# A change to a kernel

A Trainium2 kernel in raw Bass. Each change is traced through the code before it is run; then its result is given, and at the end why.

## The inputs

From the reference program:

~~~python
D_MODEL = 1024
BATCH = 1
SEQ = 512
DEPTH = 1
RET_HEADS = 4
RET_DK = 128
RET_DV = 128
RET_WIDTH = RET_HEADS * RET_DV
RET_CHUNK = 128
ROPE_BASE = 10000.0
DIFF_HEADS = 4
DIFF_DK = 64
DIFF_DV = 128
DIFF_WIDTH = DIFF_HEADS * DIFF_DV
Q_BLOCK = 128
MIX_WIDTH = RET_WIDTH + DIFF_WIDTH
COL_SIZES = (RET_HEADS * RET_DK, RET_HEADS * RET_DK, RET_WIDTH, RET_WIDTH,
             DIFF_HEADS * 2 * DIFF_DK, DIFF_HEADS * 2 * DIFF_DK, DIFF_WIDTH)
IN_COLS = sum(COL_SIZES)
COL_SPLITS = tuple(int(s) for s in np.cumsum(COL_SIZES)[:-1])
PEER_HEADS = 8
PEER_N_KEYS = 128
PEER_N_EXPERTS = PEER_N_KEYS * PEER_N_KEYS
PEER_D_QUERY = 256
PEER_D_HALF = PEER_D_QUERY // 2
PEER_TOPK = 16
PEER_TOKEN_CHUNK = 128
DEEPNORM_ALPHA = (2.0 * DEPTH) ** 0.25
DEEPNORM_BETA = (8.0 * DEPTH) ** -0.25
LN_EPS = 1e-5
kernel_name = "hymba_retnet_diffattn_peer_deepnorm"
_drawn_inputs = setup_inputs
def setup_inputs(seed: int = 0) -> dict:
    key = jax.random.key(seed)
    ks = jax.random.split(key, 24)
    nrm = lambda k, shape, s: jax.random.normal(k, shape, jnp.float32) * s
    L = DEPTH
    beta = DEEPNORM_BETA
    col_scale = jnp.concatenate([
        jnp.full((COL_SIZES[0] + COL_SIZES[1],), 1.0),
        jnp.full((COL_SIZES[2],), beta),
        jnp.full((COL_SIZES[3] + COL_SIZES[4] + COL_SIZES[5],), 1.0),
        jnp.full((COL_SIZES[6],), beta),
    ]).astype(jnp.float32)
    w_in = nrm(ks[1], (L, D_MODEL, IN_COLS), D_MODEL ** -0.5) * col_scale
    return {
        "x": nrm(ks[0], (BATCH, SEQ, D_MODEL), 1.0),
        "w_in": w_in,
        "ret_gn_g": 1.0 + nrm(ks[2], (L, RET_WIDTH), 0.02),
        "ret_gn_b": nrm(ks[3], (L, RET_WIDTH), 0.02),
        "diff_lambda_q1": nrm(ks[4], (L, DIFF_DK), 0.1),
        "diff_lambda_k1": nrm(ks[5], (L, DIFF_DK), 0.1),
        "diff_lambda_q2": nrm(ks[6], (L, DIFF_DK), 0.1),
        "diff_lambda_k2": nrm(ks[7], (L, DIFF_DK), 0.1),
        "diff_subln_g": 1.0 + nrm(ks[8], (L, DIFF_WIDTH), 0.02),
        "w_out": nrm(ks[9], (L, MIX_WIDTH, D_MODEL), MIX_WIDTH ** -0.5 * beta),
        "ln1_g": 1.0 + nrm(ks[10], (L, D_MODEL), 0.02),
        "ln1_b": nrm(ks[11], (L, D_MODEL), 0.02),
        "peer_w_query": nrm(ks[12], (L, D_MODEL, PEER_HEADS * PEER_D_QUERY), D_MODEL ** -0.5),
        "peer_sub_keys": nrm(ks[13], (L, PEER_HEADS, 2, PEER_N_KEYS, PEER_D_HALF), PEER_D_HALF ** -0.5),
        "peer_u": nrm(ks[14], (L, PEER_N_EXPERTS, D_MODEL), D_MODEL ** -0.5),
        "peer_v": nrm(ks[15], (L, PEER_N_EXPERTS, D_MODEL), beta),
        "ln2_g": 1.0 + nrm(ks[16], (L, D_MODEL), 0.02),
        "ln2_b": nrm(ks[17], (L, D_MODEL), 0.02),
    }
def setup_inputs(seed=0):
    import zlib
    import numpy as np
    out = dict(_drawn_inputs(seed))
    spreads = {}
    factors = {'ret_gn_g': 3.17, 'ret_gn_b': 3.066, 'diff_subln_g': 2.763, 'ln2_g': 2.856, 'ln2_b': 2.874}
    for name, (base, spread) in spreads.items():
        noise = np.random.default_rng([zlib.crc32(name.encode()), seed]).standard_normal(out[name].shape)
        drawn = base * np.exp(spread * noise) if base else spread * noise
        out[name] = __import__('jax').numpy.asarray(drawn.astype(out[name].dtype))
    for name, factor in factors.items():
        out[name] = (out[name] * factor).astype(out[name].dtype)
    return out
~~~

## The kernel

This version passes the check below. Parts that the changes do not touch are left out, as marked.

~~~python
import concourse.bass as bass
from concourse import mybir
from contextlib import ExitStack
fp32 = mybir.dt.float32
i32 = mybir.dt.int32
u32 = mybir.dt.uint32
ALU = mybir.AluOpType
ACT = mybir.ActivationFunctionType
AX = mybir.AxisListType
P = 128
S = 512
D = 1024
KD = D // P
NB = S // P
H = 4
HW = 512
DK = 64
HC = 16
PH = 8
TOPK = 16
E = PH * TOPK
ALPHA = 2.0 ** 0.25
LAMBDA_INIT = 0.8 - 0.6
EPS = 1e-5
LOWEST = -3.0e38
MASKED = -1.0e30
WAVES = [[0], [1, 2, 3]]
NW = 2
NW0 = 4
RING = 16
HALF = 4
HALVES = E // HALF
FIRST_V = 20
PE_GROUPS = list(range(12))
DVE_GROUPS = [j for j in range(HALVES) if j not in PE_GROUPS]
A_QUAD, B_QUAD, C_QUAD, D_QUAD = range(4)
WHERE = {}
for k in range(HALVES):
    WHERE["U", k] = (A_QUAD, B_QUAD)[k % 2] if k < FIRST_V else (D_QUAD, B_QUAD)[k % 2]
for j in PE_GROUPS:
    WHERE["V", j] = (C_QUAD, A_QUAD)[j % 2]
for j in DVE_GROUPS:
    WHERE["V", j] = (D_QUAD, B_QUAD)[j % 2] if j < 22 else (A_QUAD, B_QUAD)[j % 2]
LATER = "V0 U20 V1 U21 V2 U22 V3 U23 V4 U24 U25 V5 U26 U27 V6 U28 U29 U30 V7 U31 V8 V12 V9 V13 V14 V15 V16 V10 V17 V18 V11"
ROWS = ([("U", k) for k in range(FIRST_V)] + [(row[0], int(row[1:])) for row in LATER.split()]
        + [("V", k) for k in range(19, HALVES)])
AT = {row: p for p, row in enumerate(ROWS)}
WIDE_FROM = FIRST_V
QUAD_AT = [WHERE[row] for row in ROWS]
NF = (NB - 1) * E
NS = 18
EARLY, LATE = 6, 14
FG = 4
ND = 6
QUARTER = E // 4
RQ, RK, RV, RG, DQ, DKK, DV = range(7)
WIN, WOUT, WQ = 7, 2, 4
PER_WAVE = WIN + WOUT + WQ
ORDER = [[RQ, DQ, DKK, RK, RV, DV, RG], [RQ, RK, RV, RG, DQ, DKK, DV]]
PIECES = 4
W_SLOTS = [0, 1, 2, 3, 0, 1, 2, 3, 0, 1, 2, 0, 1] + [i % NW for i in range(PER_WAVE)]
def proj_fills():
    out = []
    for w, blocks in enumerate(WAVES):
        for g in ORDER[w]:
            if g in (DQ, DKK):
                out += [(w, g, h, "act") for h in (range(H) if w else [None])]
            else:
                out += [(w, g, b, "dve" if g in (RQ, RK, RG) else "act") for b in blocks]
    return out
FILLS = proj_fills()
def takes(n, who):
    return sum(f[3] == who for f in FILLS[:n])
def rots(n):
    return sum(f[1] in (RQ, RK) for f in FILLS[:n])
def gates(n):
    return sum(f[1] == RG for f in FILLS[:n])
def fill_of(w, g):
    return [n for n, f in enumerate(FILLS) if f[:2] == (w, g)][-1]
WEIGH_AT = [None, (2, 1), (3, 1)]
OUT, TURN, ROW = "out", "turn", "row"
BESIDE = {1: [[(ROW, 0)], [(ROW, 1)], [(ROW, 2)], [(ROW, 3)], [(ROW, 4)]],
          2: [[(OUT, 0)], [(OUT, 1)], [(ROW, 5)], [(TURN, 1), (ROW, 6)], [(ROW, 7)]],
          3: [[(OUT, 0)], [(OUT, 1)], [(ROW, 8)], [(TURN, 2), (ROW, 9)], [(ROW, 10)]]}
BEFORE_QUERY = 11
BESIDE_HEAD = {1: 5, 2: 5, 3: 4}
AFTER_NORM = {1: 4, 2: 3, 3: 11}
def tiles_before(b):
    return b * (b + 1) // 2
def ring_slots(p):
    return range(QUAD_AT[p] * HALF, (QUAD_AT[p] + 1) * HALF)
def used(p):
    return QUAD_AT[:p + 1].count(QUAD_AT[p])
def landed(p):
    return 16 * used(p)
def uses_of(quad):
    return QUAD_AT.count(quad)
WEIGH = [(0, 2), (2, 3), (3, 4)]
def weighed_by(j):
    return [n for n, (lo, hi) in enumerate(WEIGH) if lo <= j * HALF // QUARTER < hi][0] + 1
def slot_of(table, e):
    p = AT[table, e // HALF]
    return ring_slots(p)[e % HALF], used(p)
def build(nc, x, xT, w_in, ret_gn_g, ret_gn_b, lq1, lk1, lq2, lk2, subln_g, w_out, ln1_g, ln1_b,
          w_query, keysT, uv, ln2_g, ln2_b, decay, rope, ident_in, mask_in, decay_far, out):
    ctx = ExitStack()
    with ctx:
        def sb(name, shape, dt=fp32):
            return ctx.enter_context(nc.sbuf_tensor(name, shape, dt))
        def sem(name):
            return ctx.enter_context(nc.semaphore(name))
        arena = sb("arena", [P, NS * 2 * D])
        fused = [arena[:, i * 2 * D:(i + 1) * 2 * D] for i in range(NS)]
        def part(at, n, pattern=None, **sizes):
            piece = arena[:, at:at + n]
            return piece.rearrange(pattern, **sizes) if pattern else piece
        K = 2 * D
        wide = part(0, K)
        dv = part(K, K, "p (b n) -> p b n", b=NB)
        qT = part(2 * K, 1536, "p (h t) -> p h t", h=H)
        rp = part(2 * K + 1536, 512, "p (c b n) -> p c b n", c=2, b=NB)
        dqT = part(3 * K, 1536, "p (h t) -> p h t", h=H)
        swish = part(3 * K + 1536, 1536, "p (i n) -> p i n", i=3)
        work = part(3 * K + 3072, D)
        dec = part(5 * K, D, "p (c n) -> p c n", c=2)
        gn = part(5 * K + D, 1536, "p (i n) -> p i n", i=3)
        attn = part(6 * K + 512, 1536)
        keys = part(7 * K, K, "p (c n) -> p c n", c=HC)
        wt = part(8 * K, 4 * K, "p (i k n) -> p i k n", i=NW, k=KD)
        first_T = part(12 * K, D, "p (k t) -> p k t", k=KD)
        rest_T = part(12 * K + D, 3 * D, "p (k t) -> p k t", k=KD)
        wts = ([wt[:, i, :, :] for i in range(NW)]
               + [part((14 + 2 * i) * K, 2 * K, "p (k n) -> p k n", k=KD) for i in range(NW0 - NW)])
        probs = attn[:, 0:2 * HW].rearrange("p (c n) -> p c n", c=2)
        aT = attn[:, 2 * HW:3 * HW]
        qq = attn[:, :].rearrange("p (i t) -> p i t", i=4)
        sT = wide[:, :].rearrange("p (j n) -> p j n", j=NB)
        mixT = wide[:, 0:D].rearrange("p (k t) -> p k t", k=KD)
        xs = sb("xs", [P, NB, D])
        kT = sb("kT", [P, H, S])
        rv = sb("rv", [P, NB, HW])
        kT_flat = kT[:].rearrange("p h n -> p (h n)")
        rv_flat = rv[:].rearrange("p b n -> p (b n)")
        ring = ([part(14 * K + r * D, D) for r in range(8)]
                + [kT_flat[:, 0:D], kT_flat[:, D:2 * D], rv_flat[:, 0:D], rv_flat[:, D:2 * D]]
                + [part(2 * K, D), part(2 * K + D, D), part(5 * K, D), part(D, D)])
        dkT = sb("dkT", [P, H, S])
        lng = sb("lng", [P, 2, D])
        ident = sb("ident", [P, P])
        mask = sb("mask", [P, P])
        best_v = sb("best_v", [P, 4, TOPK])
        best_i = sb("best_i", [P, 4, TOPK], u32)
        cand = sb("cand", [P, 4 * TOPK * TOPK])
        top_v = sb("top_v", [P, 2, TOPK])
        top_p = sb("top_p", [P, 2 * TOPK], u32)
        pos_u = sb("pos_u", [P, 2, 2 * TOPK], u32)
        sel = sb("sel", [P, 2, 2 * TOPK])
        iota_i = sb("iota_i", [P, TOPK], i32)
        iota_f = sb("iota_f", [P, TOPK])
        idx = sb("idx", [P, NB * E], i32)
        gate = sb("gate", [P, NB * E])
        fdiag = sb("fdiag", [P, ND, P])
        hid = sb("hid", [P, NB * E])
        st = sb("st", [P, 4, 6])
        mv = sb("mv", [P, 4, 2])
        rstd = sb("rstd", [P, 4])
        lnr = sb("lnr", [P, 2 * NB])
        root = sb("root", [P, 2, 4])
        smax = sb("smax", [P, 2 * H])
        nmax = sb("nmax", [P, 2 * H])
        zsum = sb("zsum", [P, 2 * H])
        rz = sb("rz", [P, 2 * H])
        ssq = sb("ssq", [P, 4])
        lam_in = swish[:, 1, 0:4 * DK].rearrange("p (i n) -> p i n", i=4)
        lam = sb("lam", [P, 4])
        gsum = sb("gsum", [P, PH])
        scores = {0: wide[:], 1: rv[:].rearrange("p b n -> p (b n)"), 2: kT[:].rearrange("p h n -> p (h n)"),
                  3: dkT[:].rearrange("p h n -> p (h n)")}
        W = ctx.enter_context(nc.psum_tensor("W", [P, 4, HW], fp32))
        X = ctx.enter_context(nc.psum_tensor("X", [P, D], fp32))
        ACC = ctx.enter_context(nc.psum_tensor("ACC", [P, D], fp32))
        def act_T(ks, lo, hi):
            return first_T[:, ks, lo:hi] if lo < P else rest_T[:, ks, lo - P:hi - P]
        X_BANKS = [X[:, half * HW:(half + 1) * HW] for half in range(2)]
        ACC2 = W[:, 2:4, :].rearrange("p a n -> p (a n)")
        def sum_of(b):
            return ACC2 if b % 2 else ACC[:]
        def out_banks(ph):
            return [W[:, 2 * ph + half, :] for half in range(2)]
        w_landed = [sem(f"w_landed{i}") for i in range(NW0)]
        first_landed = [sem(f"first_landed{i}") for i in range(PIECES)]
        xT_landed = sem("xT_landed")
        xT_rest_landed = sem("xT_rest_landed")
        x_landed = sem("x_landed")
        x_rest_landed = sem("x_rest_landed")
        rope_landed = sem("rope_landed")
        tabs_landed = sem("tabs_landed")
        lam_landed = sem("lam_landed")
# ... lines 199 to 201 left out
        row_landed = [sem(f"row_landed{i}") for i in range(RING)]
        pair_landed = [sem(f"pair_landed{i}") for i in range(NS)]
        stored = sem("stored")
        proj_ready = sem("proj_ready")
# ... lines 206 to 213 left out
        x1_turned = sem("x1_turned")
        query_ready = sem("query_ready")
        keys_scored = sem("keys_scored")
        proj_taken_act = sem("proj_taken_act")
# ... lines 218 to 224 left out
        query_taken = sem("query_taken")
# ... lines 226 to 242 left out
        experts_ready = sem("experts_ready")
        slot_used = [sem(f"slot_used{i}") for i in range(RING)]
        weights_ready = sem("weights_ready")
        pair_dotted = sem("pair_dotted")
# ... lines 247 to 255 left out
        def wslot(w, i):
            n = w * PER_WAVE + i
            slot = W_SLOTS[n]
            return slot, 16 * sum(W_SLOTS[m] == slot for m in range(1, n + 1))
        @block.sync
        def _(sp):
            def wait_used(w, i):
                if i < WIN:
                    sp.wait_ge(proj_ready, fill_of(w, ORDER[w][i]) + 1)
                elif i < WIN + WOUT:
                    sp.wait_ge(mixer_ready, 2 * WAVES[w][-1] + i - WIN + 1)
                else:
                    s = i - WIN - WOUT
                    sp.wait_ge(query_ready, (4 + 4 * (s + 1)) if w else s + 1)
            def load_w(w, i):
                n = w * PER_WAVE + i
                slot = W_SLOTS[n]
                before = [m for m in range(n) if W_SLOTS[m] == slot]
                if before:
                    wait_used(*divmod(before[-1], PER_WAVE))
                if i < WIN:
                    src = w_in[ORDER[w][i]]
                elif i < WIN + WOUT:
                    src = w_out[i - WIN]
                else:
                    src = w_query[i - WIN - WOUT]
                src = src.rearrange("p (k n) -> p k n", k=KD)
                if n == 0:
                    each = KD // PIECES
                    for c in range(PIECES):
                        ks = slice(c * each, (c + 1) * each)
                        sp.dma_start(wts[slot][:, ks, :], src[:, ks, :]).then_inc(first_landed[c], 16)
                else:
                    sp.dma_start(wts[slot], src).then_inc(w_landed[slot], 16)
            x_b = x.rearrange("(b p) d -> p b d", p=P)
            sp.dma_start(first_T, xT[:, 0:D].rearrange("p (k t) -> p k t", k=KD)).then_inc(xT_landed, 16)
            load_w(0, 0)
            load_w(0, 1)
            sp.dma_start(rp[:], rope.rearrange("p (c b n) -> p c b n", c=2, b=NB)).then_inc(rope_landed, 16)
            sp.dma_start(ident[:], ident_in).then_inc(rope_landed, 16)
            load_w(0, 2)
            sp.dma_start(mask[:], mask_in).then_inc(tabs_landed, 16)
            for i, v in enumerate((lq1, lk1, lq2, lk2)):
                sp.dma_start(lam_in[:, i, :], v.partition_broadcast(P)).then_inc(lam_landed, 16)
            load_w(0, 3)
            sp.dma_start(dec[:], decay).then_inc(tabs_landed, 16)
            for i, v in enumerate((ret_gn_g, ret_gn_b, subln_g)):
                sp.dma_start(gn[:, i, :], v.partition_broadcast(P)).then_inc(tabs_landed, 16)
            for i in range(4, WIN):
                load_w(0, i)
            sp.dma_start(xs[:, 0, :], x_b[:, 0, :]).then_inc(x_landed, 16)
            load_w(0, WIN)
            load_w(0, WIN + 1)
            for i, v in enumerate((ln1_g, ln1_b)):
                sp.dma_start(lng[:, i, :], v.partition_broadcast(P)).then_inc(ln1_landed, 16)
            sp.dma_start(keys[:], keysT).then_inc(keys_landed, 16)
            load_w(0, WIN + WOUT)
            sp.dma_start(rest_T, xT[:, D:4 * D].rearrange("p (k t) -> p k t", k=KD)).then_inc(xT_rest_landed, 16)
            load_w(0, WIN + WOUT + 1)
            sp.dma_start(xs[:, 1:NB, :], x_b[:, 1:NB, :]).then_inc(x_rest_landed, 16)
            for i in range(WIN + WOUT + 2, PER_WAVE):
                load_w(0, i)
            for i in range(PER_WAVE):
                load_w(1, i)
            sp.wait_ge(x1_ready, NB)
            for i, v in enumerate((ln2_g, ln2_b)):
                sp.dma_start(lng[:, i, :], v.partition_broadcast(P)).then_inc(ln2_landed, 16)
            for b in range(NB):
                sp.wait_ge(block_done, b + 1)
                sp.dma_start(out[b * P:(b + 1) * P, :], xs[:, b, :]).then_inc(stored, 16)
            sp.wait_ge(stored, 16 * NB)
        @block.gpsimd
        def _(pool):
            nc.gpsimd.iota(iota_i[:], pattern=[[1, TOPK]], base=0, channel_multiplier=0).then_inc(iota_ready, 1)
            rows = uv.rearrange("e (c d) -> (e c) d", c=2)
            pool.wait_ge(mixer_ready, 2)
            pool.wait_ge(query_ready, 2)
            early = {("V", 25): (0, 3), ("V", 28): (3, EARLY)}
            def pairs(lo, hi):
                for n in range(lo, hi):
                    pair(n)
            def pair(n):
                slot = n % NS
                if n % QUARTER == 0:
                    pool.wait_ge(experts_ready, 4 + n // QUARTER + 1)
                if n == 0:
                    pool.wait_ge(mixer_ready, 2 * NB)
                    for r in range(12, RING):
                        pool.wait_ge(slot_used[r], uses_of(3))
                elif n == EARLY:
                    pool.wait_ge(keys_scored, 4 + 3 * WQ)
                elif LATE <= n < NS:
                    for r in (2 * (n - LATE), 2 * (n - LATE) + 1):
                        pool.wait_ge(slot_used[r], uses_of(r // HALF))
                elif n >= NS:
                    pool.wait_ge(pairs_summed, n - NS + 1)
                pool.indirect_dma_start(
                    out=fused[slot], out_offset=None, in_=uv,
                    in_offset=bass.IndirectOffsetOnAxis(ap=idx[:, E + n:E + n + 1], axis=0),
                ).then_inc(pair_landed[slot], 16)
            for p, (table, k) in enumerate(ROWS):
                if table == "U" and k * HALF % QUARTER == 0:
                    pool.wait_ge(experts_ready, k * HALF // QUARTER + 1)
                if p == WIDE_FROM:
                    pool.wait_ge(ret_mixed, NB)
                for m, r in enumerate(ring_slots(p)):
                    if used(p) > 1:
                        pool.wait_ge(slot_used[r], used(p) - 1)
                    e = k * HALF + m
                    pool.indirect_dma_start(
                        out=ring[r], out_offset=None, in_=rows,
                        in_offset=bass.IndirectOffsetOnAxis(ap=idx[:, e:e + 1], axis=0),
                        element_offset=0 if table == "U" else D,
                    ).then_inc(row_landed[r], 16)
                if (table, k) in early:
                    pairs(*early[table, k])
            pairs(EARLY, NF)
        @block.tensor
        def _(pe):
            fill = [0]
            def add_rows(j, lo=0, hi=HALF):
                p = AT["V", j]
                at = PE_GROUPS.index(j) * HALF
                for m, r in list(enumerate(ring_slots(p)))[lo:hi]:
                    i = at + m
                    if i == 0:
                        pe.wait_ge(ret_decayed, tiles_before(NB))
                    pe.wait_ge(row_landed[r], landed(p))
                    pe.wait_ge(diag_ready, i + 1)
                    for half in range(2):
                        last = nc.tensor.matmul(
                            ACC[:, half * HW:(half + 1) * HW], fdiag[:, i % ND, :], ring[r][:, half * HW:(half + 1) * HW],
                            start=i == 0, stop=i == len(PE_GROUPS) * HALF - 1)
                    last.then_inc(slot_used[r], 1)
            def add_pairs(b):
                if b > 1:
                    pe.wait_ge(sum_read, b - 1)
                for n in range((b - 1) * E, b * E):
                    first, last_one = n % E == 0, n % E == E - 1
                    pe.wait_ge(pair_diag_ready, n + 1)
                    for half in range(2):
                        last = nc.tensor.matmul(
                            sum_of(b)[:, half * HW:(half + 1) * HW], fdiag[:, n % ND, :],
                            fused[n % NS][:, D + half * HW:D + (half + 1) * HW], start=first, stop=last_one)
                    last.then_inc(pairs_summed, 1)
            def turn(n):
                pe.wait_ge(rot_ready, n + 1)
                if n:
                    pe.wait_ge(rot_taken, n)
                for h in range(H):
                    last = nc.tensor.transpose(W[:, 3, h * P:(h + 1) * P], work[:, h * P:(h + 1) * P], ident[:])
                last.then_inc(rot_turned, 1)
            def fill_psum(w, g, part, blocks, midway=None):
                toks = slice(blocks[0] * P, (blocks[-1] + 1) * P)
                n_tok = len(blocks) * P
                i = ORDER[w].index(g)
                slot, count = wslot(w, i)
                n = fill[0]
                assert FILLS[n][:3] == (w, g, part)
                if w or i:
                    pe.wait_ge(w_landed[slot], count)
                if n >= 3:
                    who = FILLS[n - 3][3]
                    pe.wait_ge(proj_taken_act if who == "act" else proj_taken_dve, takes(n - 2, who))
                bank = W[:, n % 3, :]
                if g not in (DQ, DKK):
                    for k in range(KD):
                        if n == 0 and k % (KD // PIECES) == 0:
                            pe.wait_ge(first_landed[k // (KD // PIECES)], 16)
                        if k == KD // 2 and midway:
                            midway()
                        last = nc.tensor.matmul(bank, act_T(k, part * P, (part + 1) * P),
                                                wts[slot][:, k, :], start=(k == 0), stop=(k == KD - 1))
                else:
                    for h in (range(H) if part is None else [part]):
                        at = h * P if part is None else 0
                        for k in range(KD):
                            last = nc.tensor.matmul(bank[:, at:at + n_tok], wts[slot][:, k, h * P:(h + 1) * P],
                                                    act_T(k, toks.start, toks.stop), start=(k == 0), stop=(k == KD - 1))
                last.then_inc(proj_ready, 1)
                fill[0] += 1
                if n and FILLS[n - 1][0] == w and FILLS[n - 1][1] in (RQ, RK):
                    if n == 1:
                        pe.wait_ge(rope_landed, 32)
# ... lines 440 to 452 left out
            def mix_0():
                pe.wait_ge(proj_taken_act, takes(fill_of(0, RV) + 1, "act"))
                retention_mix(0)
            def diff_scores_0():
                pe.wait_ge(proj_taken_act, takes(fill_of(0, DKK) + 1, "act"))
                for h in range(H):
                    for c in range(2):
                        last = nc.tensor.matmul(X[:, c * HW + h * P:c * HW + (h + 1) * P],
                                                dqT[c * DK:(c + 1) * DK, h, 0:P],
                                                dkT[c * DK:(c + 1) * DK, h, 0:P], start=True, stop=True)
                last.then_inc(diff_scored, H)
            def turn_probs_0():
                pe.wait_ge(a_ready, H)
                for h in range(H):
                    last = nc.tensor.transpose(ACC[:, HW + h * P:HW + (h + 1) * P], probs[:, 0, h * P:(h + 1) * P], ident[:])
                last.then_inc(a_turned, H)
            def diff_mix_0():
                pe.wait_ge(a_taken, H)
                pe.wait_ge(proj_taken_act, takes(fill_of(0, DV) + 1, "act"))
                for h in range(H):
                    last = nc.tensor.matmul(W[:, 2, h * P:(h + 1) * P], aT[:, h * P:(h + 1) * P],
                                            dv[:, 0, h * P:(h + 1) * P], start=True, stop=True)
                last.then_inc(diff_mixed, 1)
            def turn_half_0(half):
                pe.wait_ge(mix_ready if half else ret_gated, 1)
                src = work[:, HW:2 * HW] if half else swish[:, 0, :]
                for k in range(4):
                    last = nc.tensor.transpose(W[:, half, k * P:(k + 1) * P], src[:, k * P:(k + 1) * P], ident[:])
                last.then_inc(mix_turned, 1)
            def out_0():
                def part(half, ks, taken):
                    pe.wait_ge(mix_taken, taken)
                    slot, count = wslot(0, WIN + half)
                    pe.wait_ge(w_landed[slot], count)
                    for k in ks:
                        last = nc.tensor.matmul(W[:, 2 + half, :], mixT[:, k, :], wts[slot][:, k, :],
                                                start=(k == 4), stop=(k == 3))
                    return last
# ... lines 491 to 497 left out
            def project_1():
                blocks = WAVES[1]
                for g in ORDER[1]:
                    for part in (range(H) if g in (DQ, DKK) else blocks):
                        n = fill[0]
                        fill_psum(1, g, part, blocks)
                        if g in (DQ, DKK, DV):
                            retention_step(n - fills_before_diff)
            RETENTION = [(1, (0, 1)), (1, None), (2, (0, 1)), (2, (2,)), (2, None), (3, (0, 1)), (3, (2, 3)), (3, None)]
            fills_before_diff = fill_of(1, RG) + 1
            def retention_step(t):
                if t == 0:
                    pe.wait_ge(rot_taken, rots(len(FILLS)))
                    pe.wait_ge(proj_taken_act, takes(fills_before_diff, "act"))
                if 0 < t <= len(RETENTION):
                    b, keys_of = RETENTION[t - 1]
                    if keys_of is None:
# ... lines 515 to 528 left out
            def retention_mix(b):
                pe.wait_ge(ret_decayed, tiles_before(b + 1))
                if b > 1:
                    pe.wait_ge(ret_normed, b)
                for h in range(H):
                    for jb in range(b + 1):
                        last = nc.tensor.matmul(W[:, 3, h * P:(h + 1) * P], sT[:, jb, h * P:(h + 1) * P],
                                                rv[:, jb, h * P:(h + 1) * P], start=(jb == 0), stop=(jb == b))
                last.then_inc(ret_mixed, 1)
            def score(b, h):
                q = b - 1
                keys_n = (b + 1) * P
                if h:
                    pe.wait_ge(exps_ready, H * b + h)
                elif b > 1:
                    pe.wait_ge(mix_taken, 2 * b)
                else:
# ... lines 546 to 550 left out
            def attend(b, beside):
                for h in range(H):
                    if h < H - 1:
                        score(b, h + 1)
                    for what, j in beside[h]:
                        if what == TURN:
                            turn_x1(j, X_BANKS)
                        elif what == OUT:
                            out_part(b - 1, j, 0, KD - 2)
                        else:
                            add_rows(j, 0, HALF - 1)
                    n = H * b + h
                    pe.wait_ge(a_ready, n + 1)
                    if b == 1 and h == 0:
                        pe.wait_ge(ret_normed, NB)
                    else:
# ... lines 567 to 585 left out
            def turn_mixed(b):
                pe.wait_ge(mix_ready, b + 1)
                for half in range(2):
                    for k in range(4):
                        src = swish[:, b - 1, :] if half == 0 else work[:, HW:2 * HW]
                        last = nc.tensor.transpose(W[:, half, k * P:(k + 1) * P], src[:, k * P:(k + 1) * P], ident[:])
                    last.then_inc(mix_turned, 1)
# ... lines 593 to 604 left out
            def slot_of_out(half):
                return wslot(1, WIN + half)[0]
            def turn_x1(b, banks):
                pe.wait_ge(x1_ready, b + 1)
                for half in range(2):
                    for k in range(4):
                        c = 4 * half + k
                        last = nc.tensor.transpose(banks[half][:, k * P:(k + 1) * P],
                                                   xs[:, b, c * P:(c + 1) * P], ident[:])
                    last.then_inc(x1_turned, 1)
            def query(w, blocks):
                n_tok = len(blocks) * P
                toks = slice(blocks[0] * P, (blocks[-1] + 1) * P)
                pe.wait_ge(x1_taken, 2 * (blocks[-1] + 1))
                pe.wait_ge(keys_landed, 16)
                fq = 16 if w else 4
                for s in range(WQ):
                    slot, count = wslot(w, WIN + WOUT + s)
                    pe.wait_ge(w_landed[slot], count)
                    for i in range(4):
                        n = (4 + 4 * s + i) if w else s
                        if (w or i == 0) and n - (4 if w else 0) >= 2:
                            pe.wait_ge(query_taken, n - 1)
                        dst = W[:, 2 + n % 2, 0:n_tok] if w else W[:, 2 + n % 2, i * P:(i + 1) * P]
# ... lines 629 to 631 left out
                        if w or i == 3:
                            last.then_inc(query_ready, 1)
                    pe.wait_ge(query_taken, (4 + 4 * (s + 1)) if w else s + 1)
                    for j in range(len(blocks)):
                        n = (4 if w else 0) + s * len(blocks) + j
                        if n - (4 if w else 0) >= 2:
                            pe.wait_ge(scores_stored, n - 1)
# ... lines 639 to 661 left out
        def _(act):
            fill = [0]
            def take_rotated(w):
                n = rotated[0]
                f = [f for f in FILLS if f[1] in (RQ, RK)][n]
                act.wait_ge(rot_turned, n + 1)
                b = f[2]
                q = b - WAVES[w][0]
                dst = qT[:, :, q * P:(q + 1) * P] if f[1] == RQ else kT[:, :, b * P:(b + 1) * P]
                nc.scalar.activation(dst, W[:, 3, :].rearrange("p (h t) -> p h t", h=H), ACT.Copy).then_inc(rot_taken, 1)
                rotated[0] += 1
            rotated = [0]
            def take_fill(w, blocks):
                n_tok = len(blocks) * P
                toks = slice(blocks[0] * P, (blocks[-1] + 1) * P)
                n = fill[0]
                g, part = FILLS[n][1], FILLS[n][2]
                bank = W[:, n % 3, :]
                if g == RG:
# ... lines 681 to 688 left out
                    nc.scalar.activation(dst, bank, ACT.Tanh, scale=0.5).then_inc(tanh_ready, 1)
                elif g not in (RQ, RK):
                    act.wait_ge(proj_ready, n + 1)
                    if g == RV:
                        dst, src = rv[:, part, :], bank
                    elif g == DV:
                        dst, src = dv[:, part, :], bank
                    elif part is None:
                        src = bank.rearrange("p (h t) -> p h t", h=H)
                        dst = dqT[:, :, 0:P] if g == DQ else dkT[:, :, 0:P]
# ... lines 699 to 702 left out
                fill[0] += 1
                if n and FILLS[n - 1][0] == w and FILLS[n - 1][1] in (RQ, RK):
                    take_rotated(w)
            def project_0():
# ... lines 707 to 727 left out
            def project_1():
                for f in FILLS[fill[0]:]:
                    if fill[0] == len(FILLS) - 1:
                        gelu_0(0)
                    take_fill(1, WAVES[1])
            def diagonals(j):
                at = PE_GROUPS.index(j) * HALF
                act.wait_ge(weights_ready, weighed_by(j))
                for m in range(HALF):
                    i, e = at + m, j * HALF + m
                    if i >= ND:
                        r, count = slot_of("V", PE_GROUPS[(i - ND) // HALF] * HALF + (i - ND) % HALF)
                        act.wait_ge(slot_used[r], count)
                    nc.scalar.activation(fdiag[:, i % ND, :], ident[:], ACT.Copy,
                                         scale=gate[:, e:e + 1]).then_inc(diag_ready, 1)
            def attention(b, beside):
                keys_n = (b + 1) * P
                for h in range(H):
# ... lines 746 to 752 left out
                    for what, j in beside[h]:
                        if what == TURN:
                            take_x1(j, X_BANKS)
                        elif what == ROW:
                            diagonals(j)
                    if (b, h) == WEIGH_AT[1]:
# ... lines 759 to 767 left out
            def squares(b):
                act.wait_ge(diff_mixed, b + 1)
                for h in range(H):
                    last = nc.scalar.activation(probs[:, 1, h * P:(h + 1) * P], W[:, 2, h * P:(h + 1) * P], ACT.Square,
                                                accum_out=ssq[:, h:h + 1])
                last.then_inc(squares_ready, 1)
            def take_mixed(b):
                for half in range(2):
                    act.wait_ge(mix_turned, 2 * b + half + 1)
                    nc.scalar.activation(mixT[:, 4 * half:4 * half + 4, :],
                                         W[:, half, :].rearrange("p (k t) -> p k t", k=4),
                                         ACT.Copy).then_inc(mix_taken, 1)
            def take_x1(b, banks):
                for half in range(2):
                    act.wait_ge(x1_turned, 2 * b + half + 1)
                    nc.scalar.activation(act_T(slice(4 * half, 4 * half + 4), b * P, (b + 1) * P),
                                         banks[half].rearrange("p (k t) -> p k t", k=4),
                                         ACT.Copy).then_inc(x1_taken, 1)
            def query(w, blocks):
                n_tok = len(blocks) * P
                for n in range(4, 20) if w else range(4):
                    act.wait_ge(query_ready, n + 1)
                    if w and n % 4 == 0 and n > 4:
                        act.wait_ge(keys_scored, 4 + (n // 4 - 1) * 3)
                    if not w and n:
                        act.wait_ge(keys_scored, n)
                    src = W[:, 2 + n % 2, :]
# ... lines 795 to 799 left out
                    if not w or n % 4 == 3:
                        s = n // 4 - 1 if w else n
                        for j, b in enumerate(blocks):
                            m = (4 + 3 * s if w else s) + j
                            act.wait_ge(keys_scored, m + 1)
                            if w and s == 0 and j == 0:
                                for r in range(8, 12):
                                    act.wait_ge(slot_used[r], uses_of(2))
                            nc.scalar.activation(scores[b][:, s * HW:(s + 1) * HW], W[:, m % 2, :],
                                                 ACT.Copy).then_inc(scores_stored, 1)
            def gelu_0(call):
                lo, hi = WEIGH[call]
                cols = slice(lo * QUARTER, hi * QUARTER)
                act.wait_ge(experts_ready, hi)
                nc.scalar.activation(gate[:, cols], gate[:, cols], ACT.Exp).then_inc(gate_exp_ready, 1)
                r, count = slot_of("U", hi * QUARTER - 1)
                act.wait_ge(slot_used[r], count)
                nc.scalar.activation(hid[:, cols], hid[:, cols], ACT.Gelu).then_inc(gelu_ready, 1)
            def gate_exp(q):
                cols = slice(q * QUARTER, (q + 1) * QUARTER)
                act.wait_ge(experts_ready, q + 1)
                nc.scalar.activation(gate[:, cols], gate[:, cols], ACT.Exp).then_inc(pair_gate_ready, 1)
            def pair_group(g):
# ... lines 823 to 826 left out
                for n in range(g * FG, (g + 1) * FG):
                    if n == 0:
                        r, count = slot_of("V", PE_GROUPS[-1] * HALF + HALF - 1)
                        act.wait_ge(slot_used[r], count)
                    elif n >= ND:
                        act.wait_ge(pairs_summed, n - ND + 1)
                    nc.scalar.activation(fdiag[:, n % ND, :], ident[:], ACT.Copy,
# ... lines 834 to 845 left out
            for g in range(NF // FG):
                pair_group(g)
                if g % 8 == 6 and g // 8 + 6 < 4 * NB:
                    gate_exp(g // 8 + 6)
        @block.vector
        def _(dve):
            steps = [0]
            def link(ins):
                steps[0] += 1
                ins.then_inc(dve_step, 1)
                dve.wait_ge(dve_step, steps[0])
            def links(made):
                for ins in made:
                    steps[0] += 1
                    ins.then_inc(dve_step, 1)
                dve.wait_ge(dve_step, steps[0])
            TT = nc.vector.tensor_tensor
            TS = nc.vector.tensor_scalar
            STT = nc.vector.scalar_tensor_tensor
            def dot(e):
                if e == 0:
                    dve.wait_ge(x1_ready, 1)
                p = AT["U", e // HALF]
                r = ring_slots(p)[e % HALF]
                dve.wait_ge(row_landed[r], landed(p))
                STT(out=ring[r], in0=ring[r], scalar=1.0, in1=xs[:, 0, :], op0=ALU.mult, op1=ALU.mult,
                    accum_out=hid[:, e:e + 1]).then_inc(slot_used[r], 1)
            def weighed_sum(i):
                e = DVE_GROUPS[i // HALF] * HALF + i % HALF
                p = AT["V", e // HALF]
                r = ring_slots(p)[e % HALF]
                dve.wait_ge(row_landed[r], landed(p))
                if i:
                    before, count = slot_of("V", DVE_GROUPS[(i - 1) // HALF] * HALF + (i - 1) % HALF)
                    dve.wait_ge(slot_used[before], count)
                STT(out=xs[:, 0, :], in0=ring[r], scalar=gate[:, e:e + 1], in1=xs[:, 0, :],
                    op0=ALU.mult, op1=ALU.add).then_inc(slot_used[r], 1)
            def pair_dot(n):
                b = 1 + n // E
                slot = n % NS
                dve.wait_ge(pair_landed[slot], 16 * (n // NS + 1))
                STT(out=fused[slot][:, 0:D], in0=fused[slot][:, 0:D], scalar=1.0, in1=xs[:, b, :], op0=ALU.mult,
                    op1=ALU.mult, accum_out=hid[:, E + n:E + n + 1]).then_inc(pair_dotted, 1)
            def weigh(g):
                cols = slice(E + g * FG, E + (g + 1) * FG)
                dve.wait_ge(pair_gelu_ready, g + 1)
                TT(out=gate[:, cols], in0=gate[:, cols], in1=hid[:, cols], op=ALU.mult).then_inc(pair_weighed, 1)
            def gate_norm(q):
                dve.wait_ge(pair_gate_ready, q - 3)
                g = gate[:, q * QUARTER:(q + 1) * QUARTER].rearrange("p (h k) -> p h k", h=2)
                link(nc.vector.reduce_sum(gsum[:, 0:2], g, AX.X))
                link(nc.vector.reciprocal(gsum[:, 0:2], gsum[:, 0:2]))
                link(TT(out=g, in0=g, in1=gsum[:, 0:2].unsqueeze(2).to_broadcast([P, 2, TOPK]), op=ALU.mult))
# ... lines 899 to 911 left out
            def residual(b):
                r, count = slot_of("U", E - 1)
                dve.wait_ge(slot_used[r], count)
                link(TS(xs[:, b, :], xs[:, b, :], ALPHA, None, ALU.mult))
            def inverse_root(v, n):
                y, t = root[:, 0, 0:n], root[:, 1, 0:n]
                link(TS(t.bitcast(i32), v.bitcast(i32), 1, None, ALU.arith_shift_right))
                link(TS(y.bitcast(i32), t.bitcast(i32), -1.0, float(0x5F3759DF), ALU.mult, ALU.add))
                for step in range(3):
                    link(STT(out=t, in0=y, scalar=-0.5, in1=y, op0=ALU.mult, op1=ALU.mult))
                    link(TT(out=t, in0=t, in1=v, op=ALU.mult))
                    link(STT(out=v if step == 2 else y, in0=t, scalar=1.5, in1=y, op0=ALU.add, op1=ALU.mult))
            def normalise(b, src, gain_bias, col):
                links([nc.vector.bn_stats(st[:, half, :], src[:, half * HW:(half + 1) * HW]) for half in range(2)])
                link(nc.vector.bn_aggr(mv[:, 0, :], st[:, 0:2, :].rearrange("p a b -> p (a b)")))
                link(TS(lnr[:, col:col + 1], mv[:, 0, 1:2], EPS, None, ALU.add))
                inverse_root(lnr[:, col:col + 1], 1)
                link(STT(out=xs[:, b, :], in0=src, scalar=mv[:, 0, 0:1], in1=gain_bias[:, 0, :], op0=ALU.subtract,
                         op1=ALU.mult))
                return STT(out=xs[:, b, :], in0=xs[:, b, :], scalar=lnr[:, col:col + 1], in1=gain_bias[:, 1, :], op0=ALU.mult,
                           op1=ALU.add)
            def join_sums(b):
                if b == 0:
                    for r, count in (slot_of("V", DVE_GROUPS[-1] * HALF + HALF - 1),
                                     slot_of("V", PE_GROUPS[-1] * HALF + HALF - 1)):
                        dve.wait_ge(slot_used[r], count)
                    TT(out=xs[:, b, :], in0=xs[:, b, :], in1=sum_of(b), op=ALU.add).then_inc(sum_read, 1)
                else:
# ... lines 940 to 943 left out
            def finish(b):
                dve.wait_ge(ln2_landed, 32)
                normalise(b, xs[:, b, :], lng, NB + b).then_inc(block_done, 1)
# ... lines 947 to 963 left out
            def swish_gate(n):
                w, b = FILLS[n][0], FILLS[n][2]
                dve.wait_ge(tanh_ready, gates(n) + 1)
                STT(out=swish[:, b - WAVES[w][0], :], in0=work[:, HW:2 * HW] if w else probs[:, 0, :], scalar=1.0,
                    in1=W[:, n % 3, :], op0=ALU.add, op1=ALU.mult).then_inc(proj_taken_dve, 1)
            def fills_of(w, g):
                return [n for n, f in enumerate(FILLS) if f[0] == w and f[1] == g]
            def decay_scores(b, jb):
                off = b - jb
# ... lines 973 to 982 left out
            def retention_norm(b):
                R = W[:, 3, :]
# ... lines 985 to 1000 left out
            def softmax_max(b, h):
                keys_n = (b + 1) * P
                dve.wait_ge(diff_scored, H * b + h + 1)
                link(TT(out=W[:, 0:2, b * P:keys_n], in0=W[:, 0:2, b * P:keys_n],
                        in1=mask[:].unsqueeze(1).to_broadcast([P, 2, P]), op=ALU.add))
                link(nc.vector.reduce_max(smax[:, 0:2], W[:, 0:2, 0:keys_n], AX.X))
                TS(nmax[:, 0:2], smax[:, 0:2], -DK ** -0.5, None, ALU.mult).then_inc(max_ready, 1)
            def softmax_join(b, h):
                keys_n = (b + 1) * P
                dve.wait_ge(exps_ready, H * b + h + 1)
                link(nc.vector.reciprocal(rz[:, 0:2], zsum[:, 0:2]))
                link(TS(rz[:, 1:2], rz[:, 1:2], lam[:, 0:1], None, ALU.mult))
                link(TS(probs[:, 1, 0:keys_n], probs[:, 1, 0:keys_n], rz[:, 1:2], None, ALU.mult))
                STT(out=probs[:, 0, 0:keys_n], in0=probs[:, 0, 0:keys_n], scalar=rz[:, 0:1], in1=probs[:, 1, 0:keys_n],
                    op0=ALU.mult, op1=ALU.add).then_inc(a_ready, 1)
            def softmax_max_0():
                dve.wait_ge(diff_scored, H)
                tiles = X[:].rearrange("p (i t) -> p i t", i=2 * H)
                link(TT(out=tiles, in0=tiles, in1=mask[:].unsqueeze(1).to_broadcast([P, 2 * H, P]), op=ALU.add))
                link(nc.vector.reduce_max(smax[:], tiles, AX.X))
                TS(nmax[:], smax[:], -DK ** -0.5, None, ALU.mult).then_inc(max_ready, H)
# ... lines 1022 to 1040 left out
            def ln1(b):
                if b == 1:
                    dve.wait_ge(x_rest_landed, 16)
                dve.wait_ge(mixer_ready, 2 * (b + 1))
                src = X[:] if b else W[:, 2:4, :].rearrange("p a n -> p (a n)")
                STT(out=xs[:, b, :], in0=xs[:, b, :], scalar=ALPHA, in1=src, op0=ALU.mult,
                    op1=ALU.add).then_inc(out_read, 1)
                dve.wait_ge(out_read, b + 1)
                normalise(b, xs[:, b, :], lng, b).then_inc(x1_ready, 1)
            def retrieve(b, s):
                best_keys(b, s)
                best_pairs()
                best_experts(b, s)
# ... lines 1054 to 1084 left out
                link(nc.vector.reduce_sum(sel[:].rearrange("p c e -> p (c e)"), onehot, AX.X))
                link(TT(out=gate[:, at:at + n].rearrange("p (h k) -> p h k", h=2), in0=top_v[:],
                        in1=top_v[:, :, 0:1].to_broadcast([P, 2, TOPK]), op=ALU.subtract))
                if b == 0:
                    link(TS(sel[:, 1, :], sel[:, 1, :], 2.0, None, ALU.mult))
                STT(out=idx[:, at:at + n], in0=sel[:, 0, :], scalar=float(P if b else 2 * P), in1=sel[:, 1, :],
                    op0=ALU.mult, op1=ALU.add).then_inc(experts_ready, 1)
            dve.wait_ge(iota_ready, 1)
            link(nc.vector.tensor_copy(iota_f[:], iota_i[:]))
            dve.wait_ge(rope_landed, 32)
            rotary(fills_of(0, RQ)[0])
            dve.wait_ge(lam_landed, 64)
            lam_v = lam_in[:].rearrange("p (a b) n -> p a b n", b=2)
            link(TT(out=lam_v[:, :, 0, :], in0=lam_v[:, :, 0, :], in1=lam_v[:, :, 1, :], op=ALU.mult))
            nc.vector.reduce_sum(lam[:, 0:2], lam_v[:, :, 0, :], AX.X).then_inc(lam_dots_ready, 1)
            dve.wait_ge(tabs_landed, 5 * 16)
            link(TS(gn[:, 0:2, :], gn[:, 0:2, :], 0.5, None, ALU.mult))
            link(TS(gn[:, 2, :], gn[:, 2, :], 1.0 - LAMBDA_INIT, None, ALU.mult))
            softmax_max_0()
            rotary(fills_of(0, RK)[0])
            dve.wait_ge(lam_exp_ready, 1)
            link(TT(out=lam[:, 1:2], in0=lam[:, 3:4], in1=lam[:, 2:3], op=ALU.subtract))
            link(TS(lam[:, 0:1], lam[:, 1:2], -LAMBDA_INIT, None, ALU.add))
            softmax_join_0()
            decay_scores(0, 0)
            retention_norm(0)
            diff_norm(0)
            swish_gate(fills_of(0, RG)[0])
            dve.wait_ge(proj_taken_dve, takes(fill_of(0, RG) + 1, "dve"))
            TT(out=swish[:, 0, :], in0=work[:, 0:HW], in1=swish[:, 0, :], op=ALU.mult).then_inc(ret_gated, 1)
            dve.wait_ge(x_landed, 16)
            dve.wait_ge(ln1_landed, 32)
            ln1(0)
            taken = [0]
            def rows(n):
                for k in range(taken[0], taken[0] + n):
                    if k < E:
                        dot(k)
                    else:
                        weighed_sum(k - E)
                taken[0] += n
            retrieve(0, 0)
            retrieve(0, 1)
            for i, n in enumerate(fills_of(1, RQ) + fills_of(1, RK) + fills_of(1, RG)):
                if FILLS[n][1] == RG:
                    rows(2 * HALF)
                    swish_gate(n)
                else:
                    rows(HALF)
                    rotary(n)
                if i in (5, 6):
                    retrieve(0, i - 3)
            dve.wait_ge(rot_turned, rots(len(FILLS)))
            rows(HALF)
            for b in range(1, NB):
                for jb in range(b + 1):
                    decay_scores(b, jb)
                    if jb % 2:
                        rows(HALF)
                if b > 1:
                    rows(HALF)
                retention_norm(b)
            weights(0)
            for b in range(1, NB):
                for h in range(H):
                    softmax_max(b, h)
                    if b > 1 and h == 2:
                        rows(2)
                        ln1(b - 1)
                    else:
                        rows(BESIDE_HEAD[b])
                    if (b, h) == WEIGH_AT[1]:
                        weights(1)
                    if (b, h) == WEIGH_AT[2]:
                        weights(2)
                    softmax_join(b, h)
                rows(4)
                if b == 2:
                    rows(max(0, E - taken[0]))
                    residual(0)
                diff_norm(b)
                rows(AFTER_NORM[b])
            ln1(3)
            rows(18)
            retrieve(1, 0)
            rows(14)
            retrieve(1, 1)
            rows(E + len(DVE_GROUPS) * HALF - taken[0])
            gate_norm(4)
            gate_norm(5)
            for g in range(NF // FG):
                for n in range(g * FG, (g + 1) * FG):
                    pair_dot(n)
                    if g and n % FG == 0:
                        weigh(g - 1)
                q = g // 8 + 6
                if q < 4 * NB:
                    if g % 8 == 1:
                        best_keys(*divmod(q, 4))
                    elif g % 8 == 3:
                        best_pairs()
                    elif g % 8 == 5:
                        best_experts(*divmod(q, 4))
                    elif g % 8 == 7:
                        gate_norm(q)
                if g % 32 == 2:
                    join_sums(g // 32)
                elif g % 32 == 4:
                    finish(g // 32)
            weigh(NF // FG - 1)
            join_sums(NB - 1)
            finish(NB - 1)
def constants():
    import numpy as np
    log_g = np.log1p(-(2.0 ** (-5.0 - np.arange(H))))
    i = np.arange(P)
    rel = (i[None, :] - i[:, None])[:, None, :]
    near = np.where(rel >= 0, np.exp(np.maximum(rel, 0) * log_g[None, :, None]), 0.0)
    far = np.exp((rel + P) * log_g[None, :, None])
    decay = (np.stack([near, far], axis=1) * P ** -0.5).reshape(P, 2, HW)
    ang = np.arange(S)[:, None] * (10000.0 ** (-np.arange(64) / 64.0))[None, :]
    rope = np.stack([np.cos(ang), np.sin(ang)]).reshape(2, NB, P, 64).transpose(2, 0, 1, 3).reshape(P, -1)
    mask = np.where(i[None, :] > i[:, None], MASKED, 0.0)
    f = np.float32
    return {"decay": decay.astype(f), "rope": rope.astype(f), "ident_in": np.eye(P, dtype=f),
            "mask_in": mask.astype(f)}, [float(v) for v in np.exp(P * log_g)]
INPUTS = ["x", "xT", "w_in", "ret_gn_g", "ret_gn_b", "diff_lambda_q1", "diff_lambda_k1", "diff_lambda_q2",
          "diff_lambda_k2", "diff_subln_g", "w_out", "ln1_g", "ln1_b", "peer_w_query", "keysT", "uv",
          "ln2_g", "ln2_b", "decay", "rope", "ident_in", "mask_in"]
def kernel(**inputs):
    import numpy as np
    import concourse.bacc as bacc
    from concourse.bass_utils import run_bass_kernel_spmd
    given = {n: np.asarray(a)[0] for n, a in inputs.items()}
    xt = given["x"].T.reshape(KD, P, S).transpose(1, 0, 2)
    given["xT"] = np.concatenate([xt[:, :, 0:P].reshape(P, -1), xt[:, :, P:S].reshape(P, -1)], axis=1)
    for name in ("w_in", "w_out", "peer_w_query"):
        given[name] = given[name].reshape(KD, P, -1, HW).transpose(2, 1, 0, 3).reshape(-1, P, KD * HW)
    given["keysT"] = given["peer_sub_keys"].transpose(3, 0, 1, 2).reshape(P, HC, P)
    given["uv"] = np.concatenate([given["peer_u"], given["peer_v"]], axis=1)
    tables, decay_far = constants()
    given.update(tables)
    nc = bacc.Bacc("TRN2", target_bir_lowering=False, num_devices=1)
    arrays, aps = {}, []
    for name in INPUTS:
        a = np.ascontiguousarray(given[name])
        arrays[name] = a
        aps.append(nc.dram_tensor(name, a.shape, mybir.dt.from_np(a.dtype), kind="ExternalInput").ap())
    out = nc.dram_tensor("out", (S, D), fp32, kind="ExternalOutput").ap()
    build(nc, *aps, decay_far, out)
    r = run_bass_kernel_spmd(nc, [arrays], core_ids=[0])
    return r.results[0]["out"].reshape(1, S, D)
~~~

## The check

Each version is built for the chip and then run in the instruction-level simulator with its race detector on. The run must end, and the outputs must be finite and agree with the reference within bounds. A version can fail by a data race, a semaphore race, a deadlock, NaN or inf, wrong values, a read of memory that it has not written, or a refusal by the build. The simulator fills memory that was never written with NaN and refuses most reads of bytes that still belong to an earlier tile. The race detector takes semaphore waits and drains, with what follows from them, as order. Queue order serves between TensorE's matmuls and transposes, except in the row-tile case below; on another engine it does not order a compute instruction's write after an earlier compute instruction's read, whatever the distance. It also counts as data races, when nothing orders them, two engines on one PSUM bank and 32-partition quadrant, reads included; two matmuls from different row tiles of one tiling mode into one bank and quadrant; and two Pool instructions in which different Q7 cores both read or both write the same 16 partitions, the cores being counted from each operand's start partition. A wait on an engine's compute instruction covers its earlier compute instructions. Most reads of SBUF or PSUM bytes last written under another tensor's name are refused, padding included.

## Change 1, to the kernel above

~~~diff
--- before.py
+++ after.py
@@ -49,7 +49,8 @@
 QUAD_AT = [WHERE[row] for row in ROWS]
 NF = (NB - 1) * E
 NS = 18
-EARLY, LATE = 6, 14
+EARLY = 6
+SLOTS = [0, 1, 2, 3, 4, 5, 8, 9, 14, 15, 16, 17, 10, 11, 12, 13, 6, 7]
 FG = 4
 ND = 6
 QUARTER = E // 4
@@ -110,7 +111,7 @@
         def sem(name):
             return ctx.enter_context(nc.semaphore(name))
         arena = sb("arena", [P, NS * 2 * D])
-        fused = [arena[:, i * 2 * D:(i + 1) * 2 * D] for i in range(NS)]
+        fused = [arena[:, i * 2 * D:(i + 1) * 2 * D] for i in SLOTS]
         def part(at, n, pattern=None, **sizes):
             piece = arena[:, at:at + n]
             return piece.rearrange(pattern, **sizes) if pattern else piece
@@ -342,11 +343,15 @@
                     pool.wait_ge(mixer_ready, 2 * NB)
                     for r in range(12, RING):
                         pool.wait_ge(slot_used[r], uses_of(3))
-                elif n == EARLY:
+                elif n < NS and SLOTS[n] in (8, 9):
+                    pool.wait_ge(query_ready, 4 + 4 * (WQ - 1))
+                elif n < NS and SLOTS[n] >= 14:
+                    for r in (2 * (SLOTS[n] - 14), 2 * (SLOTS[n] - 14) + 1):
+                        pool.wait_ge(slot_used[r], uses_of(r // HALF))
+                elif n < NS and SLOTS[n] in (10, 11, 12, 13):
+                    pool.wait_ge(query_ready, 4 + 4 * WQ)
+                elif n < NS and SLOTS[n] in (6, 7):
                     pool.wait_ge(keys_scored, 4 + 3 * WQ)
-                elif LATE <= n < NS:
-                    for r in (2 * (n - LATE), 2 * (n - LATE) + 1):
-                        pool.wait_ge(slot_used[r], uses_of(r // HALF))
                 elif n >= NS:
                     pool.wait_ge(pairs_summed, n - NS + 1)
                 pool.indirect_dma_start(
@@ -1167,9 +1172,8 @@
             ln1(3)
             rows(18)
             retrieve(1, 0)
-            rows(14)
+            rows(E + len(DVE_GROUPS) * HALF - taken[0])
             retrieve(1, 1)
-            rows(E + len(DVE_GROUPS) * HALF - taken[0])
             gate_norm(4)
             gate_norm(5)
             for g in range(NF // FG):
~~~

### Trace

1. The hunks.
- Hunk 1: `LATE` is removed, and `SLOTS` is a permutation of 0..17.
- Hunk 2: `fused[i]` becomes arena slot `SLOTS[i]`, each K = 2048 floats wide. All users index `fused[n % NS]`, so `pair`, `pair_dot` and `add_pairs` remap together.
- Hunk 3: the first-use waits in `pair(n)` for n = 1..17 are now chosen by arena slot, on `query_ready`, `slot_used[0..7]` and `keys_scored`.
- Hunk 4: VectorE finishes all `rows` before `retrieve(1, 1)` instead of after it.

2. Earlier tenants of each arena slot.
- 0: `wide`, plus ring 15.
- 1: `dv`.
- 2: `qT`, `rp`, ring 12 and 13.
- 3 and 4: `dqT`, `swish`, `work`.
- 5: `dec`, `gn[0:2]`, ring 14.
- 6: `gn[2]` in the first 512 floats, then `attn` (`probs`, `aT`, `qq`).
- 7: `keys`.
- 8, 9: `wts[0]`. 10, 11: `wts[1]`.
- 12, 13: `first_T`, `rest_T`.
- 14..17: `wts[2]`, `wts[3]`, later ring 0..7.

`LATE` has no other printed use. n = 0..5 map to slots 0..5 as before, with the same waits.

3. New map: n = 6, 7 go to slots 8, 9; n = 8..11 to slots 14..17; n = 12..15 to slots 10..13; n = 16, 17 to slots 6, 7. Previously n = 6 waited `keys_scored >= 16`, and that one wait stood before all of slots 6..13.

4. n = 6, 7, wait `query_ready >= 4 + 4*3 = 16`. Is `wts[0]` free by then?
- Wave 1 uses `W_SLOTS[13 + i] = i % 2`. The query weights are i = 9 + s, so s = 0..3 use weight slots 1, 0, 1, 0.
- The last reader of `wts[0]` is therefore s = 3, not s = 2.
- `query_ready` counts: wave 0 gives 4. Wave 1 adds one per i, with n = 4 + 4s + i, so it reads 8, 12, 16, 20 after s = 0, 1, 2, 3.
- At 16, s = 2 (on `wts[1]`) is complete, and s = 3's matmuls on `wts[0]` have not been shown complete.
- On the sync queue, `load_w(1, 12)` waits for the previous user of slot 0, m = 23 = (1, 10), s = 1, that is `query_ready >= 12`. It then DMAs `w_query[3]` into arena slots 8 and 9.
- The matmul lines 629 to 631 are left out. The printed `wslot(w, WIN + WOUT + s)` and `pe.wait_ge(w_landed[slot], count)` fix which buffer s = 3 uses.

The wait of 16 matches the other weight slot. The wait of 20 given to slots 10, 11 is the one slots 8, 9 need. Whether another wait supplies the order is the next question.

5. Other waits the Pool queue passes before `pair(6)`.
- `pair(0)` waits `experts_ready >= 5`, from `retrieve(1, 0)`. This needs the scores of s = 0 for block 1, with `keys_scored` at 5 or a little more. The body of `best_keys` is left out. The call precedes everything later on VectorE, and s = 0 is the data it takes.
- `pair(0)` also waits `mixer_ready >= 8` and `slot_used[12..15]`. The first precedes `query(1)`.
- The ROWS loop ends with waits on `slot_used[r] >= used(p) - 1`. These come from `weighed_sum` on VectorE and `add_rows` on TensorE.
- The VectorE increments come from `rows(...)`, placed after `retrieve(1, 0)` and, by hunk 4, before `retrieve(1, 1)`. `weighed_sum` waits only on `row_landed` and `slot_used`, so it carries nothing from TensorE later than s = 0.
- The TensorE increments come from `add_rows`: rows 0..10 are in `BESIDE`, and row 11 is `BEFORE_QUERY`. ScalarE's `query` waits `slot_used[8..11]` at s = 0, which places these early. The TensorE main sequence is in the left-out lines 639 to 661.
- `experts_ready` is next waited at n = 32.

No printed wait ahead of `pair(6)` implies `query_ready >= 20`, nor `w_landed[0]` at its final count.

6. Consequence. At `query_ready = 16`, Pool issues the indirect DMA into arena 8K..9K, then 9K..10K.
- TensorE at that point waits `query_taken >= 16`, scores the keys for s = 2, and only afterwards reads `wts[0]` for s = 3. Those reads have no order against the gather's write.
- The SP write of `w_query[3]` to the same bytes is also unordered against the gather. Pool knows TensorE up to s = 2, whose `w_landed` wait was on slot 1. The Trainium skill, in "DMA: Bandwidth & Descriptors", states that only the completion semaphore orders two DMAs, and that completion is not FIFO per issuing engine.
- The only later edge runs through `pair_landed[6]`, waited by `pair_dot(6)` on VectorE. TensorE's `query` does not wait on it.

Both pairs of accesses lack order on every schedule, which is a write-against-read and write-against-write race on SBUF.

7. n = 8..11, slots 14..17. r = 2*(slot − 14) gives (0, 1), (2, 3), (4, 5), (6, 7). Ring r lies at `14*K + r*D`, so the bytes match. `uses_of(r // HALF)` is the final count of quads A and B. Each ring slot's last reader increments `slot_used[r]`, which closes this group.

8. n = 12..15, wait `query_ready >= 20`. `wts[1]` is last read at s = 2 and last loaded by (1, 11), which TensorE waited for. `act_T` is last read at s = 3. The increment sits on the last matmul, and a wait covers that engine's earlier instructions. ScalarE's `take_x1` writes precede through `x1_taken`. These four slots are ordered.

9. n = 16, 17, wait `keys_scored >= 16`. The 12 wave-1 score groups n = 4..15 are the last readers of `qq` and `keys`. ScalarE's writes of `qq` precede them through `query_taken`. `gn[2]` is last read in `diff_norm(3)`, before `ln1(3)` and `x1_ready`, which `turn_x1` and `query` follow. Nothing is open here.

10. Deadlock from hunk 4? `rows` totals 128 + 20*4 = 208 either way.
- The remaining `weighed_sum` calls need V rows from Pool. Pool's early pairs at V25 need `experts_ready >= 5`, already given by `retrieve(1, 0)`, and `slot_used[12..15]`. Quad D's last use is V20, consumed within earlier rows in either order.
- On Pool, `experts_ready >= 6` is needed only at n = 32, after the ROWS loop.
- The waits at 16 and 20 depend on TensorE and ScalarE, whose printed `query` waits (`query_taken`, `keys_scored`, `scores_stored`, `slot_used[8..11]` among them) do not need pairs 6 onward.

No cycle forms. `retrieve(1, 1)` still precedes `gate_norm(5)`.

11. n ≥ 18 waits `pairs_summed >= n − 17` for `fused[n % NS]`. For example n = 383 uses index 5 with wait 366. `pair_landed` is indexed by the same `n % NS`, so the remap leaves reuse intact. Space is unchanged.

12. Weighing. One fault stands: the gathers for n = 6, 7 overwrite `wts[0]` at `query_ready >= 16`, while the load of `w_query[3]` and the s = 3 matmuls are unordered against them. Wrong values could follow if the gather lands first, but the missing order holds on every schedule and is met first. The forecast is a data race on arena slots 8 and 9.

Verdict before the run: it fails with a data race (chance of passing: 4 in 100).

### Result

The version failed with a data race.

~~~text
RaceCondition: Single-core race (core 0)
WRITE(arena) without proper synchronization with prior op READ(arena) which is PE instruction #1013, but this WRITE is only synchronized with PE instructions through #1000. The current op is SDMA packets on SWDGE queue 0 (qPoolDynamic) engines 0,1,2,3,4,5,6,7,8,9,10,11,12,13,14,15 (#262 on engine 0).
Prior Instruction I-4036 :  PE Matmult wait:S[query_taken]>=15 out=[dt.float32@W_set+1024:[[2048, 128], [1, 384]]] in=[dt.float32@arena_set+25600:[[36864, 128], [1, 384]], dt.float32@arena_set+16384:[[36864, 128], [1, 128]]] start_tensor_calc=True stop_tensor_calc=False tile_size=(128, 128) tile_position=(0, 0) 
Current Instruction I-1178 :  PL DMACopy out=[dt.float32@arena_set+16384:[[36864, 128], [1, 2048]]] in=[dt.float32@uv_set:[[2048, 16384], [1, 2048]], dt.int32@idx_set+134:[[512, 128], [1, 1]], R[Pool_last_index_1176]] queue=qPoolDynamic mode=Copy oob_is_err=True cce_op=AluOpType.bypass single_packet=False ant_dge_precooked=False  update:S[pair_landed6]+=16
~~~

## Trying a fix

Steps 4 and 6 found it: DMA I-1178, index column 134 (n = 6), writes arena 16384, read by matmul I-4036 at s = 3. The early pair needs bytes dead at 16; `wts[1]`, slots 10 and 11, is. Slots 8 and 9 need 20. Swapping them keeps the early wait.

~~~diff
--- before.py
+++ after.py
@@ -51,5 +51,5 @@
 NS = 18
 EARLY = 6
-SLOTS = [0, 1, 2, 3, 4, 5, 8, 9, 14, 15, 16, 17, 10, 11, 12, 13, 6, 7]
+SLOTS = [0, 1, 2, 3, 4, 5, 10, 11, 14, 15, 16, 17, 8, 9, 12, 13, 6, 7]
 FG = 4
 ND = 6
@@ -344,10 +344,10 @@
                     for r in range(12, RING):
                         pool.wait_ge(slot_used[r], uses_of(3))
-                elif n < NS and SLOTS[n] in (8, 9):
+                elif n < NS and SLOTS[n] in (10, 11):
                     pool.wait_ge(query_ready, 4 + 4 * (WQ - 1))
                 elif n < NS and SLOTS[n] >= 14:
                     for r in (2 * (SLOTS[n] - 14), 2 * (SLOTS[n] - 14) + 1):
                         pool.wait_ge(slot_used[r], uses_of(r // HALF))
-                elif n < NS and SLOTS[n] in (10, 11, 12, 13):
+                elif n < NS and SLOTS[n] in (8, 9, 12, 13):
                     pool.wait_ge(query_ready, 4 + 4 * WQ)
                 elif n < NS and SLOTS[n] in (6, 7):
~~~

At `query_ready` 16 the last load of `wts[1]` has landed and its s = 2 matmuls are done. At 20 the same holds for `wts[0]` and `act_T`. `SLOTS` stays a permutation of 0..17, and `pair_landed` is still indexed by n, so no count or space total moves. The remaining risk is a hidden fault around the moved `retrieve(1, 1)`, whose body is partly left out; steps 7 to 11 make that unlikely. Chance of passing: 90 in 100.

The patched version passed the check.

The run confirms that slots 10 and 11 are free at `query_ready` 16 and slots 8 and 9 at 20, and that the moved `retrieve(1, 1)` hides no second fault under the check; the patched version was not run on a chip. The patch cures the fault. Pairs 6 and 7 keep their early wait, and hunk 4 stays. That hunk was not tested alone.

## Why change 1 failed

The deciding rule is the check's: a write needs semaphore order after an earlier read by another engine, and a wait covers only the instructions up to the one that gives the counted increment. Before the change, `pool.wait_ge(keys_scored, 4 + 3 * WQ)` at `n == EARLY` came after all of s = 3.

A chip would be exposed too. The Trainium skill, "Trainium Architecture — The Big Picture", states that engines synchronize only through semaphores, so expert rows could replace the s = 3 weights (not run).

The trace in hindsight. Step 4 decided it, and it holds. The failing run settles step 5's open point: no left-out line ordered the gather after s = 3. Step 6's second fault, the load of `w_query[3]` against the gather, is not named by the message. The patched version lacks it, because 20 follows s = 3's `w_landed` wait, and the last load of `wts[1]` is likewise covered by s = 2's. Step 5 is too broad in one place: the wait on `slot_used[8..11]` ends with row 10's increments, while V11 lies in quad A and gives none of them, so that wait by itself does not place row 11; its place is in left-out lines. Left-out lines carried parts of step 4 (the query matmul), step 5 (`best_keys`, the TensorE sequence), step 6 (key scoring) and step 9 (`diff_norm`).

To carry over. When a buffer is remapped onto bytes of a rotating weight slot and released by an earlier semaphore count, run the slot formula (`i % NW`, with the index offset) to find which step last reads those bytes. Then check that the waited count, or another wait that orders the new write, comes after that step.
